# A change to a kernel

A Trainium2 kernel in raw Bass. Each change is traced through the code before it is run; then its result is given, and at the end why.

## The inputs

From the reference program:

~~~python
D_MODEL = 1024
BATCH = 1
SEQ = 256
DEPTH = 2
N_BRANCH = 4
MIX_W = 256
SGU_GROUPS = 4
SGU_CHUNK = 128
N_Q_HEADS = 4
N_KV_HEADS = 2
HEAD_DIM = 64
WINDOW = 128
ROT_DIM = HEAD_DIM // 4
ROPE_THETA = 500000.0
SHORT_CONV = 3
CONFORMER_CONV = 31
N_GROUPS = 4
EXPERTS_PER_GROUP = 4
N_EXPERTS = N_GROUPS * EXPERTS_PER_GROUP
TOP_K = 2
D_EXPERT = 256
EPS = 1e-6
IN_WIDTHS = (MIX_W, MIX_W,
             N_Q_HEADS * HEAD_DIM, N_KV_HEADS * HEAD_DIM, N_KV_HEADS * HEAD_DIM,
             MIX_W, MIX_W, MIX_W,
             MIX_W, MIX_W)
D_IN = sum(IN_WIDTHS)
kernel_name = 'hybrid_gated_branches_hier_moe'
_drawn_inputs = setup_inputs
def setup_inputs(seed: int = 0) -> dict:
    key = jax.random.key(seed)
    ks = jax.random.split(key, 32)
    L = DEPTH
    f32 = jnp.float32
    def nrm(k, shape, scale):
        return jax.random.normal(k, shape, dtype=f32) * scale
    def gain(k, shape):
        return 1.0 + nrm(k, shape, 0.02)
    return {
        'x': nrm(ks[0], (BATCH, SEQ, D_MODEL), 1.0),
        'positions': jnp.broadcast_to(jnp.arange(SEQ, dtype=jnp.int32)[None], (BATCH, SEQ)),
        'norm1_g': gain(ks[1], (L, D_MODEL)),
        'w_in': nrm(ks[2], (L, D_MODEL, D_IN), D_MODEL ** -0.5),
        'sgu_ln_g': gain(ks[3], (L, MIX_W)),
        'sgu_ln_b': nrm(ks[4], (L, MIX_W), 0.02),
        'sgu_w': nrm(ks[5], (L, SGU_GROUPS, SGU_CHUNK, SGU_CHUNK), SGU_CHUNK ** -0.5),
        'sgu_b': gain(ks[6], (L, SGU_GROUPS, SGU_CHUNK)),
        'q_norm_g': gain(ks[7], (L, HEAD_DIM)),
        'k_norm_g': gain(ks[8], (L, HEAD_DIM)),
        'sinks': nrm(ks[9], (L, N_Q_HEADS), 0.5),
        'conv3_w': nrm(ks[10], (L, SHORT_CONV, MIX_W), SHORT_CONV ** -0.5),
        'conv31_w': nrm(ks[11], (L, CONFORMER_CONV, MIX_W), CONFORMER_CONV ** -0.5),
        'conv31_b': nrm(ks[12], (L, MIX_W), 0.02),
        'cnorm_g': gain(ks[13], (L, MIX_W)),
        'cnorm_b': nrm(ks[14], (L, MIX_W), 0.02),
        'w_branch': nrm(ks[15], (L, N_BRANCH, MIX_W, D_MODEL), MIX_W ** -0.5),
        'w_gate': nrm(ks[16], (L, D_MODEL, N_BRANCH * D_MODEL), D_MODEL ** -0.5),
        'b_gate': nrm(ks[17], (L, N_BRANCH * D_MODEL), 0.02),
        'w_o': nrm(ks[18], (L, D_MODEL, D_MODEL), D_MODEL ** -0.5),
        'norm2_g': gain(ks[19], (L, D_MODEL)),
        'w_group': nrm(ks[20], (L, D_MODEL, N_GROUPS), D_MODEL ** -0.5),
        'b_group': nrm(ks[21], (L, N_GROUPS), 0.01),
        'w_expert': nrm(ks[22], (L, D_MODEL, N_EXPERTS), D_MODEL ** -0.5),
        'b_expert': nrm(ks[23], (L, N_EXPERTS), 0.01),
        'w_e_gate': nrm(ks[24], (L, N_EXPERTS, D_MODEL, D_EXPERT), D_MODEL ** -0.5),
        'w_e_up': nrm(ks[25], (L, N_EXPERTS, D_MODEL, D_EXPERT), D_MODEL ** -0.5),
        'w_e_down': nrm(ks[26], (L, N_EXPERTS, D_EXPERT, D_MODEL), D_EXPERT ** -0.5),
    }
def setup_inputs(seed=0):
    import zlib
    import numpy as np
    out = dict(_drawn_inputs(seed))
    spreads = {}
    factors = {'sgu_ln_g': 20.708,
     'sgu_ln_b': 13.836,
     'q_norm_g': 4.017,
     'k_norm_g': 6.623,
     'sinks': 69.518,
     'cnorm_g': 12.097,
     'cnorm_b': 12.986,
     'b_gate': 3.25,
     'b_group': 90.123,
     'b_expert': 20.924,
     'sgu_b': 5.951,
     'norm2_g': 3.518}
    for name, (base, spread) in spreads.items():
        noise = np.random.default_rng([zlib.crc32(name.encode()), seed]).standard_normal(out[name].shape)
        drawn = base * np.exp(spread * noise) if base else spread * noise
        out[name] = __import__('jax').numpy.asarray(drawn.astype(out[name].dtype))
    for name, factor in factors.items():
        out[name] = (out[name] * factor).astype(out[name].dtype)
    return out
~~~

## The kernel

This version passes the check below. Parts that the changes do not touch are left out, as marked.

~~~python
from contextlib import ExitStack
import numpy as np
import concourse.bass as bass
from concourse import mybir
F32 = mybir.dt.float32
F32R = mybir.dt.float32r
I32 = mybir.dt.int32
ALU = mybir.AluOpType
ACT = mybir.ActivationFunctionType
AX = mybir.AxisListType.X
P = 128
EPS = 1e-6
ROPE_THETA = 500000.0
NEG = -1.0e30
RAW = 4
PART = 4
UNIT = 2048
DMAS = 2
def trunk(nc, x_in, positions, norm1_g, w_in, sgu_ln_g, sgu_ln_b, sgu_w, sgu_b, q_norm_g, k_norm_g, sinks,
          conv3_w, conv31_w, conv31_b, cnorm_g, cnorm_b, w_branch, w_gate, b_gate, w_o,
          norm2_g, w_group, b_group, w_expert, b_expert, w_e_gate, w_e_up, w_e_down, out):
    DEPTH, D, D_IN = w_in.shape
    SEQ = x_in.shape[1]
    T = SEQ // P
    KT = D // P
    NBR, MIX = w_branch.shape[1], w_branch.shape[2]
    CT = MIX // P
# ... lines 28 to 31 left out
    NH = NQ + NKV
    ROT = HD // 4
    HALF = ROT // 2
    K3, K31 = conv3_w.shape[1], conv31_w.shape[1]
    NG = w_group.shape[2]
    NE = w_expert.shape[2]
    EPG = NE // NG
    F = w_e_gate.shape[3]
    FT = F // P
    NR = NG + NE
# ... lines 42 to 47 left out
               ("down", 1, 0), ("gu", 3, 0), ("gu", 3, 1), ("down", 2, 0), ("down", 3, 0)]
# ... lines 49 to 54 stand in the diff
        return UNIT // 2 if kind == "in_last" or (kind == "out" and h == 1) else UNIT
    class At:
        def __init__(self, l, passes, moe):
            self.l, self.passes, self.moe = l, passes, moe
        def unit(self, n):
            return (self.l + 1) * NA + self.passes * NM + n if self.moe else self.l * NA + self.passes * NM + n
        def ring(self, n):
            return self.unit(n) + 1
        def slot(self, n, ring):
            return n % ring
        def landed(self, n):
            layers = self.l + 1 if self.moe else self.l
            return 16 * DMAS * (layers * (NA // RAW) + self.passes * (NM // RAW) + n // RAW + 1)
    with ExitStack() as ctx:
# ... lines 69 to 78 left out
        xn = sb("xn", [P, T, KT, P])
        gates = sb("gates", [P, 8, T, 512])
        y_hi = sb("y_hi", [P, NBR, CT * SEQ], F32R)
        y_lo = sb("y_lo", [P, NBR, CT * SEQ], F32R)
# ... lines 83 to 87 left out
        bx = sb("bx", [P, CT, K3 - 1 + SEQ])
        dpad = sb("dpad", [P, CT, K31 - 1 + SEQ])
        d_sig = sb("d_sig", [P, CT, SEQ])
        d_acc = sb("d_acc", [P, CT, SEQ])
        y_tmp = sb("y_tmp", [P, CT * SEQ])
# ... lines 93 to 114 left out
        icol = sb("icol", [P, NG])
# ... lines 116 to 122 left out
        cos_sin = sb("cos_sin", [P, 2, T, HALF])
        ssq = sb("ssq", [P, T])
# ... lines 125 to 136 left out
        r1 = take(24 * T).rearrange("p (i t) -> p i t", t=T)
        r4 = take(12 * T * NG).rearrange("p (i t g) -> p i t g", t=T, g=NG)
        lg = take(T * NR).rearrange("p (t r) -> p t r", t=T)
        cmf = take(T * 8).rearrange("p (t m) -> p t m", t=T)
# ... lines 141 to 143 left out
        pr = take(T * NE).rearrange("p (t g e) -> p t g e", t=T, g=NG)
        cmr = sb("cmr", [P, T, 16], F32R)
        tab_f = sb("tab_f", [P, 3, 8])
        tab = sb("tab", [P, 3, 8], I32)
# ... lines 148 to 153 left out
        z_hi = y_lo[:, 2:4, :].rearrange("p a s -> p (a s)")
        z_lo = y_hi[:, 0:2, :].rearrange("p a s -> p (a s)")
# ... lines 156 to 163 left out
        sel = y_hi[:, 0:2, :].rearrange("p a s -> p (a s)").rearrange("p (t s) -> p t s", t=T)
        sel_t = y_hi[:, 2, 0:SEQ]
# ... lines 166 to 168 left out
        merged = xnf.rearrange("p (t d) -> p t d", t=T)
# ... lines 170 to 173 left out
        rope = p_flat[:, 1024:1024 + 4 * T * NH * HALF].rearrange("p (i t h j) -> p i t h j", i=4, t=T, h=NH)
# ... lines 175 to 177 left out
        posb = y_tmp[:, SEQ:2 * SEQ]
        yc_out = c_gate[:, :, :].rearrange("p c s -> p (c s)")
        dn = [y_tmp[:, 0:SEQ], y_tmp[:, SEQ:2 * SEQ], c_b[:, 0, :]]
        bank = [ctx.enter_context(nc.psum_tensor(f"bank{i}", [P, 512], F32)) for i in range(8)]
# ... lines 182 to 184 left out
        unit_used = sem("unit_used")
# ... lines 186 to 193 left out
        def S(name):
            if name not in names:
                names[name] = sem(name)
            return names[name]
# ... lines 198 to 204 left out
            def do(self, ins):
                ins.then_inc(self.s, 1)
                self.n += 1
                self.eng.wait_ge(self.s, self.base + self.n)
# ... lines 209 to 216 left out
        def _(sp):
# ... lines 218 to 247 left out
            def load(at, n, kind, i, h, l, e=None, table=False):
# ... lines 249 to 252 left out
                dst = raw[:, slot, :]
# ... lines 254 to 292 left out
            with sp.Fori(0, DEPTH) as l:
                before = sp.value_load(tab[0:1, 0, 7:8], min_val=0, max_val=DEPTH * (NG + 1))
# ... lines 295 to 302 left out
                with sp.Fori(NG - 1, npass) as p:
                    g = sp.value_load(tab[0:1, 0, bass.ds(p, 1)], min_val=0, max_val=NG - 1)
                    at = At(l, before + p, True)
                    for n, (kind, i, h) in enumerate(units_m):
                        load(at, n, kind, i, h, l, g * EPG + i)
                nxt = (l + 1) % DEPTH
                first_units(At(l + 1, before + npass, False), nxt)
# ... lines 310 to 320 stand in the diff
            sp.wait_ge(par_r, 16 * 5 * (DEPTH + 1))
            sp.wait_ge(stored, 16 * T)
# ... lines 323 to 386 left out
        def _(act):
            a = nc.scalar
            def hi(at, n):
                slot = at.slot(n, RAW)
                act.wait_ge(landed[slot], at.landed(n))
                act.wait_ge(unit_used, at.ring(n))
                w = width(n, at.moe)
# ... lines 394 to 418 stand in the diff
                    act.wait_ge(S("n1_t"), 4 * l + k // 2 + 1)
# ... lines 420 to 422 left out
                a.activation(bg_hi[:, :], bg_raw[:, :], ACT.Copy).then_inc(S("bg_hi_done"), 1)
# ... lines 424 to 427 left out
                for t in range(T):
                    last = a.activation(v_n[:, t, :], bank[1][:, MIX * t:MIX * t + MIX], ACT.Gelu_apprx_tanh,
                                        accum_out=v_mu[:, t:t + 1])
# ... lines 431 to 449 left out
                def gate(b):
                    used(at, G0 + 2 * b + 1)
                    for t in range(T):
                        if b == 6 and t == 0:
                            act.wait_ge(S("o_done"), l + 1)
                        a.activation(gates[:, b, t, :], bank[(2 * b + t + 1) % 4][:, :],
                                     ACT.Sigmoid).then_inc(S("gates_done"), 1)
# ... lines 457 to 466 left out
                for t in range(T):
                    for h in range(NQ):
                        a.activation(sc[t][:, h, :], sc[t][:, h, :], ACT.Exp, bias=st[:, 1, t, h:h + 1],
                                     accum_out=st[:, 2, t, h:h + 1]).then_inc(S("exp_done"), 1)
# ... lines 471 to 478 left out
                for i, b in enumerate((7, 4, 5)):
                    act.wait_ge(S("p_tp"), 3 * l + i + 1)
                    a.activation(p_t[:, 4 * i:4 * i + 4, :].rearrange("p a s -> p (a s)"), bank[b][:, :],
                                 ACT.Copy).then_inc(S("p_t_done"), 1)
                hi(at, 22)
                act.wait_ge(S("ya_done"), l + 1)
                a.activation(y_hi[:, 0, :], u_t[:, :], ACT.Copy).then_inc(S("y_hi_done"), 1)
                act.wait_ge(S("yc_done"), l + 1)
                a.activation(y_hi[:, 2, :], yc_out, ACT.Copy).then_inc(S("y_hi_done"), 1)
                hi(at, 23)
                gate(4)
# ... lines 490 to 516 stand in the diff
                    a.activation(h_hi[:, 2 * q:2 * q + 2, :].rearrange("p k s -> p (k s)"), bank[q][:, :],
                                 ACT.Copy).then_inc(S("m_hi_done"), 1)
# ... lines 519 to 523 left out
                for t in range(T):
                    act.wait_ge(S("x_mid"), 4 * l + 2 * t + 2)
                    a.activation(xn[:, t, :, :].rearrange("p k s -> p (k s)"), x[:, t, :], ACT.Square,
                                 accum_out=ssq[:, t:t + 1]).then_inc(S("n2_ssq"), 1)
                scale_rows(l, "n2", 0)
                for t in range(T):
# ... lines 530 to 533 left out
                    a.activation(xt_hi[:, t, :, :], xn[:, t, :, :], ACT.Copy).then_inc(S("xt_hi_done"), 1)
# ... lines 535 to 539 left out
                hi(at, 2)
# ... lines 541 to 557 stand in the diff
                    tile = act.value_load(tab[0:1, 1, bass.ds(p + 1, 1)], min_val=0, max_val=NG - 1)
                    PP = before + p
                    at = At(l, PP, True)
                    def silu(e):
                        act.wait_ge(unit_used, at.unit((1, 3, 6, 9)[e]) + PART + 1)
                        a.activation(sil[:, e % 2, :], bank[6 + e % 2][:, 0:F], ACT.Silu).then_inc(S("sil_done"), 1)
                    def hidden(e):
                        act.wait_ge(S("hid_tp"), EPG * PP + e + 1)
# ... lines 566 to 573 stand in the diff
                    silu(1)
# ... lines 575 to 583 left out
                    a.activation(g_hi[:, :, :], xg[:, :, bass.ds(tile * P, P)], ACT.Copy).then_inc(S("gp_hi"), 1)
                    hidden(3)
# ... lines 586 to 593 stand in the diff
        def _(dve):
            v = nc.vector
            step = Steps(dve, dve_step)
            def lo(at, n):
                slot, part = at.slot(n, RAW), at.slot(n, PART)
                dve.wait_ge(hi_done, at.unit(n) + 1)
                w = width(n, at.moe)
                v.tensor_tensor(w_lo[:, part, 0:w], raw[:, slot, 0:w], w_hi[:, part, 0:w].bitcast(F32),
                                ALU.subtract).then_inc(split_done, 1)
# ... lines 603 to 609 stand in the diff
            v.tensor_copy(bsel[:, 4:8, :].rearrange("p b s -> p (b s)"), bsel_f[0:16, 0:512]).then_inc(S("bsel_copied"), 1)
            dve.wait_ge(pos_loaded, 16)
            ang = rope[:, 0, 0:2, 0:2, :]
# ... lines 613 to 628 left out
                step.do(v.scalar_tensor_tensor(out=ang, in0=cyc, scalar=-c, in1=ang, op0=ALU.mult, op1=ALU.add))
# ... lines 630 to 641 stand in the diff
                v.tensor_scalar(ssq[:, :], ssq[:, :], 1.0 / D, EPS, ALU.mult, ALU.add).then_inc(S(n + "_ms"), 1)
            def scale_rows(l, n, t):
                dve.wait_ge(S(n + "_rs"), l + 1)
                v.tensor_scalar(xn[:, t, :, :], x[:, t, :].rearrange("q (p c) -> q c p", c=KT), rstd[:, t:t + 1], None,
# ... lines 646 to 653 stand in the diff
                at = At(l, before, False)
                rstd_input(l, "n1")
                scale_rows(l, "n1", 1)
# ... lines 657 to 686 left out
                v.tensor_tensor(v_n[:, :, :], v_n[:, :, :], bc(lnb[:, :], [P, T, MIX], 1), ALU.add).then_inc(S("vn_done"), 1)
# ... lines 688 to 691 left out
                step.do(v.tensor_reduce(qkss[:, :], qk[:, :, :, :].rearrange("p t h d -> p (t h) d"), AX, ALU.add))
                v.tensor_scalar(qkss[:, :], qkss[:, :], 1.0 / HD, EPS, ALU.mult, ALU.add).then_inc(S("qk_ms"), 1)
# ... lines 694 to 699 stand in the diff
                    step.do(v.tensor_tensor(qk[:, t, 0:NQ, :].rearrange("p (b a) d -> p a b d", a=2),
                                            qkin[:, t, 0:NQ, :].rearrange("p (a b) d -> p a b d", a=2),
                                            bc(rs[:, t, 0:NQ].rearrange("p (a b) -> p a b", a=2), [P, 2, 2, HD], 3),
# ... lines 703 to 716 left out
                used = lambda n: dve.wait_ge(unit_used, at.unit(n) + PART + 1)
# ... lines 718 to 793 left out
                for i, (src, n) in enumerate(((u_t[:, :], 0), (yc_out, 2))):
                    dve.wait_ge(S("y_hi_done"), 4 * l + i + 1)
                    v.tensor_tensor(y_lo[:, n, :], src, y_hi[:, n, :].bitcast(F32), ALU.subtract).then_inc(S("y_lo_done"), 1)
# ... lines 797 to 799 left out
                dve.wait_ge(S("y_hi_done"), 4 * l + 3)
                v.tensor_tensor(y_lo[:, 1, :], bank[6][:, :], y_hi[:, 1, :].bitcast(F32), ALU.subtract).then_inc(S("y_lo_done"), 1)
# ... lines 802 to 853 stand in the diff
                merge(2)
                lo(at, 32)
                merge(3)
                for q in range(4):
                    dve.wait_ge(S("m_hi_done"), 4 * l + q + 1)
                    v.tensor_tensor(h_lo[:, 2 * q:2 * q + 2, :].rearrange("p k s -> p (k s)"), bank[q][:, :],
                                    h_hi[:, 2 * q:2 * q + 2, :].rearrange("p k s -> p (k s)").bitcast(F32),
# ... lines 861 to 874 stand in the diff
                    v.tensor_tensor(xt_lo[:, t, :, :], xn[:, t, :, :], xt_hi[:, t, :, :].bitcast(F32),
                                    ALU.subtract).then_inc(S("xt_lo_done"), 1)
# ... lines 877 to 887 left out
                el = lg[:, :, NG:NR].rearrange("p t (g e) -> p t g e", g=NG)
                b4 = lambda ap: bc(ap, [P, T, NG], 2)
                wi = lambda i: bc(widx[:, i, :], [P, T, NG], 1)
                def first_max(dst, val, m, i):
                    step.do(v.tensor_reduce(m, val, AX, ALU.max))
                    step.do(v.tensor_tensor(dst, val, b4(m), ALU.is_equal))
                    step.do(v.tensor_tensor(dst, dst, wi(0), ALU.mult))
                    step.do(v.tensor_reduce(r1[:, i, :], dst, AX, ALU.max))
# ... lines 896 to 920 stand in the diff
                                               op0=ALU.mult, op1=ALU.add))
                step.do(v.scalar_tensor_tensor(out=r1[:, 16, :], in0=r1[:, 13, :], scalar=float(P), in1=rk,
# ... lines 923 to 927 left out
                step.do(v.tensor_tensor(pos, r1[:, 15, :], r1[:, 16, :], ALU.add))
                for t in range(T):
# ... lines 930 to 935 stand in the diff
                step.do(v.tensor_tensor(r1[:, 20, :], r1[:, 19, :], r1[:, 8, :], ALU.mult))
                step.do(v.tensor_tensor(r1[:, 19, :], r1[:, 19, :], r1[:, 10, :], ALU.mult))
# ... lines 938 to 942 left out
                v.tensor_tensor(cmf[:, :, 0:4], r4[:, 9], cmf[:, :, 4:8], ALU.subtract).then_inc(S("cmf_done"), 1)
                dve.wait_ge(S("cm_hi_done"), l + 1)
                v.tensor_tensor(cmr[:, :, 8:16], cmf[:, :, :], cmr[:, :, 0:8].bitcast(F32), ALU.subtract).then_inc(S("cm_lo_done"), 1)
# ... lines 946 to 954 left out
                v.tensor_copy(tab[:, :, :], tab_f[:, :, :]).then_inc(S("tab_ready"), 1)
                dve.wait_ge(S("posb_done"), l + 1)
                step.do(v.tensor_copy(posb[:, :], bank[3][:, 0:SEQ]))
                dve.wait_ge(S("cw_done"), l + 1)
                step.do(v.tensor_copy(cwf[:, :, :], bank[0][:, 0:NG * 16].rearrange("p (g n) -> p g n", g=NG)))
# ... lines 960 to 966 stand in the diff
                    v.tensor_scalar(xg[:, k, :], bank[4 + k % 4][:, :], g2[:, k:k + 1], None, ALU.mult).then_inc(S("g_dve"), 1)
                assert step.n == DVE_STEPS, ("dve steps of a layer", step.n)
                npass = dve.value_load(tab[0:1, 0, 6:7], min_val=NG, max_val=NG + 1)
                dve.wait_ge(S("gp_hi"), before + l + 1)
                v.tensor_tensor(g_lo[:, :, :], xg[:, :, 0:P], g_hi[:, :, :].bitcast(F32), ALU.subtract).then_inc(S("gp_lo"), 1)
                v.memset(sel_t.bitcast(F32), 0.0).then_inc(S("selt_done"), 1)
                with dve.Fori(0, npass) as p:
# ... lines 974 to 976 left out
                    PP = before + p
                    at = At(l, PP, True)
                    cwf2 = cwt.rearrange("p q e -> p (q e)")
                    def hidden(e):
                        dve.wait_ge(S("sil_done"), EPG * PP + e + 1)
# ... lines 982 to 984 left out
                    def hidden_lo(e):
                        dve.wait_ge(S("hd_hi_done"), EPG * PP + e + 1)
                        v.tensor_tensor(hd_lo[:, e % 2, :, :].rearrange("p f s -> p (f s)"), bank[6 + e % 2][:, 0:F],
# ... lines 988 to 995 stand in the diff
# ... lines 996 to 1005 left out
                    dve.wait_ge(S("gp_hi"), PP + l + 2)
                    v.tensor_tensor(g_lo[:, :, :], xg[:, :, bass.ds(tile_next * P, P)], g_hi[:, :, :].bitcast(F32),
                                    ALU.subtract).then_inc(S("gp_lo"), 1)
# ... lines 1009 to 1027 stand in the diff
            tp = nc.tensor.transpose
# ... lines 1029 to 1042 left out
            with pe.Fori(0, DEPTH) as l:
                before = pe.value_load(tab[0:1, 0, 7:8], min_val=0, max_val=DEPTH * (NG + 1))
# ... lines 1045 to 1099 left out
                def gate_block(b):
                    for t in range(T):
                        if b == 0 and t == 0:
                            pe.wait_ge(S("win_act"), 7 * l + 6)
                        elif b == 0:
                            pe.wait_ge(S("win_dve"), 2 * l + 1)
                        elif b == 1 and t == 0:
                            pe.wait_ge(S("win_dve"), 2 * l + 2)
                        elif b == 1:
                            pe.wait_ge(S("win_act"), 7 * l + 7)
                        else:
                            pe.wait_ge(S("gates_done"), 16 * l + 2 * (b - 2) + t + 1)
                        mm(bank[(2 * b + t + 1) % 4][:, :], bsel[:, b, :], bg[:, :], start=True, stop=False)
                    for h in range(2):
                        n = G0 + 2 * b + h
                        ready(at, n)
                        wp = parts(at, n, "p (c m) -> p c m", c=4)
                        for kk in range(4):
                            for t in range(T):
                                last = tokens((2 * b + t + 1) % 4, both(wp, kk), 4 * h + kk, t, False,
                                              4 * h + kk == KT - 1)
                        last.then_inc(unit_used, 1)
# ... lines 1122 to 1172 left out
                for h in range(NQ):
# ... lines 1174 to 1176 left out
                    mm(bank[6][r, o:o + P], vv(0), p_t[:, h, :], start=True, stop=True)
                    mm(bank[6][r, o + P:o + 2 * P], vv(0), p_t[:, 4 + 2 * h, :], start=True, stop=False)
# ... lines 1179 to 1204 stand in the diff
                        t, h = i // 2, i % 2
                        for c in range(CT):
                            last = three(bank[4 * (n % 2) + i][:, :],
# ... lines 1208 to 1220 stand in the diff
                    wp = parts(at, O0 + j, "p (c m) -> p c m", c=2)
# ... lines 1222 to 1246 left out
                pe.wait_ge(S("goh_done"), l + 1)
# ... lines 1248 to 1251 left out
                mm(bank[2][:, 2 * NG:3 * NG], ones[:, :], r4[:, 3, 1, :], start=False, stop=True).then_inc(S("rank_done"), 1)
                pe.wait_ge(S("sel_done"), T * (l + 1))
# ... lines 1254 to 1260 stand in the diff
                    last.then_inc(S("g_tp"), 1)
                    if k == 3:
# ... lines 1263 to 1276 stand in the diff
                       skip_group_check=True)
# ... lines 1278 to 1285 left out
                with pe.Fori(0, npass) as p:
                    PP = before + p
# ... lines 1288 to 1299 left out
                    def hidden_tp(e):
                        pe.wait_ge(S("hid_done"), EPG * PP + e + 1)
# ... lines 1302 to 1304 left out
                    def down(e, n):
                        ready(at, n)
# ... lines 1307 to 1312 stand in the diff
                        last.then_inc(unit_used, 1)
# ... lines 1314 to 1318 left out
                    pe.wait_ge(S("selt_done"), PP + l + 1)
# ... lines 1320 to 1349 left out
~~~

## The check

Each version is built for the chip and then run in the instruction-level simulator with its race detector on. The run must end, and the outputs must be finite and agree with the reference within bounds. A version can fail by a data race, a semaphore race, a deadlock, NaN or inf, wrong values, a read of memory that it has not written, or a refusal by the build. The simulator fills memory that was never written with NaN and refuses most reads of bytes that still belong to an earlier tile. The race detector takes semaphore waits and drains, with what follows from them, as order. Queue order serves between TensorE's matmuls and transposes, except in the row-tile case below; on another engine it does not order a compute instruction's write after an earlier compute instruction's read, whatever the distance. It also counts as data races, when nothing orders them, two engines on one PSUM bank and 32-partition quadrant, reads included; two matmuls from different row tiles of one tiling mode into one bank and quadrant; and two Pool instructions in which different Q7 cores both read or both write the same 16 partitions, the cores being counted from each operand's start partition. A wait on an engine's compute instruction covers its earlier compute instructions. Most reads of SBUF or PSUM bytes last written under another tensor's name are refused, padding included.

## Change 1, to the kernel above

~~~diff
--- before.py
+++ after.py
@@ -49,6 +49,7 @@
     NA, NM = len(units_a), len(units_m)
     assert all(n % r == 0 for n in (NA, NM) for r in (RAW, PART))
     G0, Y0, O0 = 10, 26, 30
+    GA = 6
     AHEAD = PART - 1
     def width(n, moe):
         kind, _, h = ("gu", 0, 0) if moe else units_a[n]
@@ -310,11 +311,11 @@
                 sp.wait_ge(S("x_mid"), 4 * (l + 1))
                 norm_gains(nxt)
                 mixer_parameters(nxt)
-                sp.wait_ge(S("g_dve"), 4 * (l + 1))
-                sp.wait_ge(S("g_act"), 4 * (l + 1))
+                sp.wait_ge(S("g_dve"), (KT - GA) * (l + 1))
+                sp.wait_ge(S("g_act"), GA * (l + 1))
                 router_parameters(nxt)
             for t in range(T):
-                sp.wait_ge(S("x_out"), 4 * (DEPTH - 1) + 2 * t + 2)
+                sp.wait_ge(S("x_out"), 2 * T * DEPTH + 2 * t + 2)
                 sp.dma_start(out[0, P * t:P * t + P, :], x[:, t, :]).then_inc(stored, 16)
             sp.wait_ge(par_a, 16 * 14 * (DEPTH + 1))
             sp.wait_ge(par_g, 16 * (DEPTH + 1))
@@ -394,25 +395,23 @@
                 a.activation(w_hi[:, at.slot(n, PART), 0:w], raw[:, slot, 0:w], ACT.Copy).then_inc(hi_done, 1)
             def used(at, n):
                 act.wait_ge(unit_used, at.unit(n) + PART + 1)
-            def sum_squares(l, n):
-                for t in range(T):
-                    a.activation(xn[:, t, :, :].rearrange("p k s -> p (k s)"), x[:, t, :], ACT.Square,
-                                 accum_out=ssq[:, t:t + 1]).then_inc(S(n + "_ssq"), 1)
             def scale_rows(l, n, t):
                 act.wait_ge(S(n + "_rs"), l + 1)
                 a.activation(xn[:, t, :, :], x[:, t, :].rearrange("q (p c) -> q c p", c=KT), ACT.Identity,
                              scale=rstd[:, t:t + 1]).then_inc(S(n + "_xa"), 1)
-            act.wait_ge(S("angles"), 1)
-            a.activation(cos_sin[:, :, :, :], rope[:, 0, 0:2, 0:2, :], ACT.Sin).then_inc(S("rope_ready"), 1)
             act.wait_ge(x_loaded, 16 * T)
             for n in range(AHEAD):
                 hi(At(0, 0, False), n)
+            act.wait_ge(S("angles"), 1)
+            a.activation(cos_sin[:, :, :, :], rope[:, 0, 0:2, 0:2, :], ACT.Sin).then_inc(S("rope_ready"), 1)
             act.wait_ge(S("tab_zero"), 1)
             with act.Fori(0, DEPTH) as l:
                 before = act.value_load(tab[0:1, 0, 7:8], min_val=0, max_val=DEPTH * (NG + 1))
                 at = At(l, before, False)
-                act.wait_ge(S("x_ready"), l + 1)
-                sum_squares(l, "n1")
+                for t in range(T):
+                    act.wait_ge(S("x_out"), 2 * T * l + 2 * t + 2)
+                    a.activation(xn[:, t, :, :].rearrange("p k s -> p (k s)"), x[:, t, :], ACT.Square,
+                                 accum_out=ssq[:, t:t + 1]).then_inc(S("n1_ssq"), 1)
                 scale_rows(l, "n1", 0)
                 act.wait_ge(par_g, 16 * (l + 1))
                 for k in range(KT):
@@ -490,27 +489,28 @@
                 act.wait_ge(S("o_done"), l + 1)
                 a.activation(y_hi[:, 1, :], bank[6][:, :], ACT.Copy).then_inc(S("y_hi_done"), 1)
                 hi(at, 24)
+                hi(at, 25)
                 gate(5)
+                hi(at, 26)
                 act.wait_ge(S("dc_done"), l + 1)
                 a.activation(d_sig[:, :, :].rearrange("p c s -> p (c s)"), d_acc[:, :, :].rearrange("p c s -> p (c s)"),
                              ACT.Square).then_inc(S("dsq_done"), 1)
+                hi(at, 27)
+                gate(6)
+                hi(at, 28)
+                gate(7)
+                hi(at, 29)
                 act.wait_ge(S("dv_done"), l + 1)
                 a.activation(dn[1], dn[0], ACT.Ln).then_inc(S("dln_done"), 1)
                 act.wait_ge(S("dln_done"), l + 1)
                 a.activation(dn[1], dn[1], ACT.Exp, scale=-0.5).then_inc(S("dr0_done"), 1)
-                hi(at, 25)
-                hi(at, 26)
-                hi(at, 27)
-                gate(6)
                 act.wait_ge(S("dx_done"), l + 1)
                 for c in range(CT):
                     a.activation(d_sig[:, c, :], d_acc[:, c, :], ACT.Silu, bias=cols[:, c, K31 + 2:K31 + 3],
                                  scale=cols[:, c, K31 + 1:K31 + 2]).then_inc(S("yd_done"), 1)
                 act.wait_ge(S("yd_done"), CT * (l + 1))
                 a.activation(y_hi[:, 3, :], d_sig[:, :, :].rearrange("p c s -> p (c s)"), ACT.Copy).then_inc(S("y_hi_done"), 1)
-                hi(at, 28)
-                gate(7)
-                for n in range(29, 33):
+                for n in range(30, 33):
                     hi(at, n)
                 for q in range(4):
                     act.wait_ge(S("m_tp"), 4 * l + q + 1)
@@ -541,17 +541,18 @@
                 act.wait_ge(S("gd_done"), l + 1)
                 a.activation(r4[:, 2, :, :].rearrange("p t g -> p (t g)"), r4[:, 1, :, :].rearrange("p t g -> p (t g)"),
                              ACT.Exp).then_inc(S("ge_done"), 1)
-                act.wait_ge(S("dm_done"), l + 1)
-                a.activation(r1[:, 8, :], r1[:, 7, :], ACT.Exp).then_inc(S("x2_done"), 1)
-                act.wait_ge(S("cmf_done"), l + 1)
-                a.activation(cmr[:, :, 0:8], cmf[:, :, :], ACT.Copy).then_inc(S("cm_hi_done"), 1)
-                for k in range(0, KT, 2):
+                for k in range(GA):
                     act.wait_ge(S("g_tp"), KT * l + k + 1)
                     a.activation(xg[:, k, :], bank[4 + k % 4][:, :], ACT.Identity,
                                  scale=g2[:, k:k + 1]).then_inc(S("g_act"), 1)
+                    if k == 3:
+                        act.wait_ge(S("dm_done"), l + 1)
+                        a.activation(r1[:, 8, :], r1[:, 7, :], ACT.Exp).then_inc(S("x2_done"), 1)
+                act.wait_ge(S("cmf_done"), l + 1)
+                a.activation(cmr[:, :, 0:8], cmf[:, :, :], ACT.Copy).then_inc(S("cm_hi_done"), 1)
                 act.wait_ge(S("tab_ready"), l + 1)
-                act.wait_ge(S("g_dve"), 4 * (l + 1))
-                act.wait_ge(S("g_act"), 4 * (l + 1))
+                act.wait_ge(S("g_dve"), (KT - GA) * (l + 1))
+                act.wait_ge(S("g_act"), GA * (l + 1))
                 npass = act.value_load(tab[0:1, 0, 6:7], min_val=NG, max_val=NG + 1)
                 a.activation(g_hi[:, :, :], xg[:, :, 0:P], ACT.Copy).then_inc(S("gp_hi"), 1)
                 with act.Fori(0, npass) as p:
@@ -566,8 +567,8 @@
                         a.activation(hd_hi[:, e % 2, :, :].rearrange("p f s -> p (f s)"), bank[6 + e % 2][:, 0:F],
                                      ACT.Copy).then_inc(S("hd_hi_done"), 1)
                     hi(at, 3)
+                    hi(at, 4)
                     silu(0)
-                    hi(at, 4)
                     hi(at, 5)
                     hidden(0)
                     hi(at, 6)
@@ -586,8 +587,11 @@
                     ahead = At(l, PP + 1, True)
                     hi(ahead, 0)
                     hi(ahead, 1)
-                    used(at, 11)
                     for h in range(2):
+                        if h == 0:
+                            act.wait_ge(S("y_bank"), PP + 1)
+                        else:
+                            used(at, 11)
                         a.activation(z_hi[:, 512 * h:512 * h + 512], bank[4 + h][:, :], ACT.Copy).then_inc(S("z_hi_done"), 1)
                     hi(ahead, 2)
         @block.vector
@@ -603,7 +607,10 @@
             def bc(ap, shape, axis):
                 return ap.unsqueeze(axis).to_broadcast(shape)
             v.memset(dpad[:, :, 0:K31 - 1], 0.0).then_inc(split_done, RAW)
-            v.memset(bx[:, :, 0:K3 - 1], 0.0).then_inc(unit_used, PART)
+            v.memset(bx[:, 0, 0:K3 - 1], 0.0).then_inc(unit_used, PART)
+            v.memset(bx[:, 1, 0:K3 - 1], 0.0).then_inc(S("x_out"), 2 * T)
+            step.do(v.memset(tab_f[:, :, :], 0.0))
+            v.tensor_copy(tab[:, :, :], tab_f[:, :, :]).then_inc(S("tab_zero"), 1)
             dve.wait_ge(pool_consts, 24)
             v.tensor_copy(bsel[:, 0:4, :].rearrange("p b s -> p (b s)"), bsel_f[0:16, 0:512]).then_inc(S("bsel_copied"), 1)
             dve.wait_ge(pool_consts, 27)
@@ -630,12 +637,8 @@
             step.do(v.tensor_scalar(ang[:, 0], ang[:, 0], float(np.float32(np.pi / 2)), None, ALU.add))
             pi = float(np.float32(3.1415925))
             v.tensor_scalar(ang, ang, pi, -pi, ALU.min, ALU.max).then_inc(S("angles"), 1)
-            n_first = step.n
-            dve.wait_ge(S("rope_ready"), 1)
-            step.do(v.memset(tab_f[:, :, :], 0.0))
             for i in range(3):
                 step.do(v.tensor_copy(tab_f[:, i, 0:NG], widx[:, 1, :]))
-            v.tensor_copy(tab[:, :, :], tab_f[:, :, :]).then_inc(S("tab_zero"), 1)
             n_first = step.n
             def rstd_input(l, n):
                 dve.wait_ge(S(n + "_ssq"), T * (l + 1))
@@ -646,8 +649,6 @@
                                 ALU.mult).then_inc(S(n + "_xd"), 1)
             for n in range(AHEAD):
                 lo(At(0, 0, False), n)
-            dve.wait_ge(S("tab_zero"), 1)
-            v.memset(y_tmp[:, 0:1], 0.0).then_inc(S("x_ready"), 1)
             with dve.Fori(0, DEPTH) as l:
                 before = dve.value_load(tab[0:1, 0, 7:8], min_val=0, max_val=DEPTH * (NG + 1))
                 step.at(n_first + DVE_STEPS * l)
@@ -694,6 +695,7 @@
                 lo(at, 8)
                 lo(at, 9)
                 lo(at, 10)
+                dve.wait_ge(S("rope_ready"), 1)
                 dve.wait_ge(S("qk_rs"), l + 1)
                 rs = qkrs[:, :].rearrange("p (t h) -> p t h", t=T)
                 for t in range(T):
@@ -802,52 +804,47 @@
                 lo(at, 24)
                 step.upto(step.n)
                 v.tensor_copy(c_b[:, 0, 0:1], d_acc[:, 0, 0:1]).then_inc(S("conv_done"), 1)
+                lo(at, 25)
+                lo(at, 26)
                 dve.wait_ge(S("dsum_done"), l + 1)
                 v.scalar_tensor_tensor(out=d_acc[:, :, :], in0=bc(bank[4][:, 0:SEQ], [P, CT, SEQ], 1), scalar=-1.0 / MIX,
                                        in1=d_acc[:, :, :], op0=ALU.mult, op1=ALU.add).then_inc(S("dc_done"), 1)
+                lo(at, 27)
+                lo(at, 28)
                 dve.wait_ge(S("dvar_done"), l + 1)
                 v.tensor_scalar(dn[0], bank[5][:, 0:SEQ], 1.0 / MIX, EPS, ALU.mult, ALU.add).then_inc(S("dv_done"), 1)
+                lo(at, 29)
                 dve.wait_ge(S("dr0_done"), l + 1)
                 step.do(v.tensor_tensor(dn[2], dn[1], dn[1], ALU.mult))
                 step.do(v.tensor_tensor(dn[2], dn[2], dn[0], ALU.mult))
                 step.do(v.tensor_scalar(dn[2], dn[2], -0.5, 1.5, ALU.mult, ALU.add))
                 step.do(v.tensor_tensor(dn[1], dn[1], dn[2], ALU.mult))
                 v.tensor_tensor(d_acc[:, :, :], d_acc[:, :, :], bc(dn[1], [P, CT, SEQ], 1), ALU.mult).then_inc(S("dx_done"), 1)
-                lo(at, 25)
-                lo(at, 26)
-                lo(at, 27)
-                dve.wait_ge(S("y_hi_done"), 4 * (l + 1))
-                v.tensor_tensor(y_lo[:, 3, :], d_sig[:, :, :].rearrange("p c s -> p (c s)"), y_hi[:, 3, :].bitcast(F32),
-                                ALU.subtract).then_inc(S("y_lo_done"), 1)
-                lo(at, 28)
-                lo(at, 29)
+                def conformer_low():
+                    dve.wait_ge(S("y_hi_done"), 4 * (l + 1))
+                    v.tensor_tensor(y_lo[:, 3, :], d_sig[:, :, :].rearrange("p c s -> p (c s)"),
+                                    y_hi[:, 3, :].bitcast(F32), ALU.subtract).then_inc(S("y_lo_done"), 1)
                 def merge(n):
                     dve.wait_ge(S("gates_done"), 16 * l + 4 * n + 4)
-                    for t in range(T):
-                        for h in range(2):
-                            i = 2 * t + h
-                            if i < 3:
-                                dve.wait_ge(S("y_job"), 12 * l + 3 * n + i + 1)
-                            else:
-                                used(Y0 + n)
-                            ps = bank[4 * (n % 2) + i][:, :]
-                            dst = merged[:, t, 512 * h:512 * h + 512]
-                            gt = gates[:, 2 * n + h, t, :]
-                            if n == 0:
-                                v.tensor_tensor(dst, ps, gt, ALU.mult).then_inc(S("y_evac"), 1)
-                            else:
-                                v.tensor_tensor(gt, ps, gt, ALU.mult).then_inc(S("y_evac"), 1)
-                    if n:
-                        dve.wait_ge(S("y_evac"), 16 * l + 4 * n + 4)
-                        for t in range(T):
-                            v.tensor_tensor(merged[:, t, :].rearrange("p (h n) -> p h n", h=2),
-                                            merged[:, t, :].rearrange("p (h n) -> p h n", h=2),
-                                            gates[:, 2 * n:2 * n + 2, t, :], ALU.add).then_inc(S("m_add"), 1)
-                        if n < NBR - 1:
-                            dve.wait_ge(S("m_add"), 6 * l + 2 * n)
-                    elif n == 0:
-                        dve.wait_ge(S("y_evac"), 16 * l + 4)
+                    for i in range(4):
+                        t, h = i // 2, i % 2
+                        if i < 3:
+                            dve.wait_ge(S("y_job"), 12 * l + 3 * n + i + 1)
+                        else:
+                            used(Y0 + n)
+                        ps = bank[4 * (n % 2) + i][:, :]
+                        dst = merged[:, t, 512 * h:512 * h + 512]
+                        gt = gates[:, 2 * n + h, t, :]
+                        if n == 0:
+                            v.tensor_tensor(dst, ps, gt, ALU.mult).then_inc(S("y_evac"), 1)
+                        else:
+                            v.tensor_tensor(gt, ps, gt, ALU.mult).then_inc(S("y_evac"), 1)
+                            dve.wait_ge(S("y_evac"), 16 * l + 4 * n + i + 1)
+                            if n > 1:
+                                dve.wait_ge(S("m_add"), 12 * l + 4 * (n - 2) + i + 1)
+                            v.tensor_tensor(dst, dst, gt, ALU.add).then_inc(S("m_add"), 1)
                 merge(0)
+                conformer_low()
                 lo(at, 30)
                 merge(1)
                 lo(at, 31)
@@ -861,14 +858,15 @@
                                     ALU.subtract).then_inc(S("m_lo_done"), 1)
                 for n in range(33, NA):
                     lo(at, n)
+                at_m = At(l, before, True)
+                lo(at_m, 0)
+                lo(at_m, 1)
                 used(NA - 1)
                 for i in range(4):
                     xs = x[:, i // 2, 512 * (i % 2):512 * (i % 2) + 512]
                     v.tensor_tensor(xs, bank[4 + i][:, :], xs, ALU.add).then_inc(S("x_mid"), 1)
-                at = At(l, before, True)
-                lo(at, 0)
+                at = at_m
                 rstd_input(l, "n2")
-                lo(at, 1)
                 scale_rows(l, "n2", 1)
                 for t in range(T):
                     dve.wait_ge(S("xt_hi_done"), T * l + t + 1)
@@ -896,25 +894,15 @@
                     step.do(v.tensor_tensor(dst, dst, b4(r1[:, i, :]), ALU.is_equal))
                 goh, gm = r4[:, 0], r1[:, 0]
                 first_max(goh, gl, gm, 1)
+                v.tensor_copy(r4[:, 3], goh).then_inc(S("goh_done"), 1)
                 v.tensor_tensor(r4[:, 1], gl, b4(gm), ALU.subtract).then_inc(S("gd_done"), 1)
-                v.tensor_copy(r4[:, 3], goh).then_inc(S("goh_done"), 1)
-                step.do(v.tensor_tensor(pr, el, bc(goh, [P, T, NG, EPG], 3), ALU.mult))
-                ein, oh1, e2, oh2 = r4[:, 4], r4[:, 5], r4[:, 6], r4[:, 7]
-                step.do(v.tensor_reduce(ein, pr.rearrange("p t g e -> p t e g"), AX, ALU.add))
-                first_max(oh1, ein, r1[:, 3], 4)
-                step.do(v.scalar_tensor_tensor(out=e2, in0=oh1, scalar=NEG, in1=ein, op0=ALU.mult, op1=ALU.add))
-                first_max(oh2, e2, r1[:, 5], 6)
-                v.tensor_tensor(r1[:, 7, :], r1[:, 5, :], r1[:, 3, :], ALU.subtract).then_inc(S("dm_done"), 1)
-                dve.wait_ge(S("ge_done"), l + 1)
-                step.do(v.tensor_reduce(r1[:, 9, :], r4[:, 2], AX, ALU.add))
-                step.do(v.reciprocal(r1[:, 10, :], r1[:, 9, :]))
+                for i, w in ((12, 1), (13, 2)):
+                    step.do(v.tensor_tensor(r4[:, 8], goh, wi(w), ALU.mult))
+                    step.do(v.tensor_reduce(r1[:, i, :], r4[:, 8], AX, ALU.add))
                 dve.wait_ge(S("rank_done"), l + 1)
                 step.do(v.tensor_tensor(r4[:, 8], bank[2][:, 0:T * NG].rearrange("p (t g) -> p t g", t=T), goh, ALU.mult))
                 step.do(v.tensor_reduce(r1[:, 11, :], r4[:, 8], AX, ALU.add))
                 step.do(v.tensor_copy(cnt[:, 0, :], bank[2][:, T * NG:T * NG + NG]))
-                for i, w in ((12, 1), (13, 2)):
-                    step.do(v.tensor_tensor(r4[:, 8], goh, wi(w), ALU.mult))
-                    step.do(v.tensor_reduce(r1[:, i, :], r4[:, 8], AX, ALU.add))
                 rk, ov = r1[:, 11, :], r1[:, 14, :]
                 step.do(v.tensor_scalar(ov, rk, float(P), None, ALU.is_ge))
                 step.do(v.scalar_tensor_tensor(out=r1[:, 15, :], in0=r1[:, 12, :], scalar=float(P), in1=rk,
@@ -930,6 +918,16 @@
                     v.tensor_scalar(sel[:, t, :], iota[:, :], r1[:, 17, t:t + 1], None, ALU.is_equal).then_inc(S("sel_done"), 1)
                 for t in range(T):
                     v.tensor_scalar(diag[:, t, :], ident[:, :], r1[:, 17, t:t + 1], None, ALU.mult).then_inc(S("diag_done"), 1)
+                step.do(v.tensor_tensor(pr, el, bc(goh, [P, T, NG, EPG], 3), ALU.mult))
+                ein, oh1, e2, oh2 = r4[:, 4], r4[:, 5], r4[:, 6], r4[:, 7]
+                step.do(v.tensor_reduce(ein, pr.rearrange("p t g e -> p t e g"), AX, ALU.add))
+                first_max(oh1, ein, r1[:, 3], 4)
+                step.do(v.scalar_tensor_tensor(out=e2, in0=oh1, scalar=NEG, in1=ein, op0=ALU.mult, op1=ALU.add))
+                first_max(oh2, e2, r1[:, 5], 6)
+                v.tensor_tensor(r1[:, 7, :], r1[:, 5, :], r1[:, 3, :], ALU.subtract).then_inc(S("dm_done"), 1)
+                dve.wait_ge(S("ge_done"), l + 1)
+                step.do(v.tensor_reduce(r1[:, 9, :], r4[:, 2], AX, ALU.add))
+                step.do(v.reciprocal(r1[:, 10, :], r1[:, 9, :]))
                 dve.wait_ge(S("x2_done"), l + 1)
                 step.do(v.tensor_scalar(r1[:, 18, :], r1[:, 8, :], 1.0, None, ALU.add))
                 step.do(v.reciprocal(r1[:, 19, :], r1[:, 18, :]))
@@ -960,7 +958,7 @@
                 step.do(v.tensor_tensor(cwt[:, :, :].rearrange("p (m g) e -> p g m e", m=2),
                                         cwf[:, :, 0:8].rearrange("p g (m e) -> p g m e", m=2),
                                         cwf[:, :, 8:16].rearrange("p g (m e) -> p g m e", m=2), ALU.add))
-                for k in range(1, KT, 2):
+                for k in range(GA, KT):
                     if k == KT - 1:
                         dve.wait_ge(S("tab_ready"), l + 1)
                     dve.wait_ge(S("g_tp"), KT * l + k + 1)
@@ -988,8 +986,8 @@
                                         hd_hi[:, e % 2, :, :].rearrange("p f s -> p (f s)").bitcast(F32),
                                         ALU.subtract).then_inc(S("hd_lo_done"), 1)
                     lo(at, 3)
+                    lo(at, 4)
                     hidden(0)
-                    lo(at, 4)
                     lo(at, 5)
                     hidden_lo(0)
                     lo(at, 6)
@@ -1009,19 +1007,20 @@
                     hidden_lo(3)
                     ahead = At(l, PP + 1, True)
                     lo(ahead, 0)
-                    lo(ahead, 1)
+                    dve.wait_ge(S("scattered"), PP + l + 1)
+                    v.tensor_scalar(sel_t, posb[:, :], icol[:, bass.ds(tile, 1)], None, ALU.is_equal)
                     for h in range(2):
                         dve.wait_ge(S("z_hi_done"), 2 * PP + h + 1)
-                        v.tensor_tensor(z_lo[:, 512 * h:512 * h + 512], bank[4 + h][:, :],
-                                        z_hi[:, 512 * h:512 * h + 512].bitcast(F32), ALU.subtract)
-                    v.tensor_scalar(sel_t, posb[:, :], icol[:, bass.ds(tile, 1)], None, ALU.is_equal).then_inc(S("selt_done"), 1)
+                        last = v.tensor_tensor(z_lo[:, 512 * h:512 * h + 512], bank[4 + h][:, :],
+                                               z_hi[:, 512 * h:512 * h + 512].bitcast(F32), ALU.subtract)
+                    last.then_inc(S("selt_done"), 1)
+                    lo(ahead, 1)
                     lo(ahead, 2)
                 dve.wait_ge(S("scattered"), before + npass + l + 1)
                 for i in range(4):
                     xs = x[:, i // 2, 512 * (i % 2):512 * (i % 2) + 512]
                     v.tensor_tensor(xs, bank[i][:, :], xs, ALU.add).then_inc(S("x_out"), 1)
-                dve.wait_ge(S("x_out"), 4 * (l + 1))
-                v.memset(y_tmp[:, 0:1], 0.0).then_inc(S("x_ready"), 1)
+                dve.wait_ge(S("x_out"), 2 * T * (l + 2))
         @block.tensor
         def _(pe):
             mm = nc.tensor.matmul
@@ -1179,26 +1178,28 @@
                     last = mm(bank[6][r, o + P:o + 2 * P], vv(1), p_t[:, 5 + 2 * h, :], start=False, stop=True)
                 last.then_inc(S("o_done"), 1)
                 gate_block(5)
+                gate_block(6)
                 pe.wait_ge(S("conv_done"), l + 1)
                 for c in range(CT):
                     last = mm(bank[4][:, 0:SEQ], ones[:, :], d_acc[:, c, :], start=c == 0, stop=c == CT - 1)
                 last.then_inc(S("dsum_done"), 1)
+                gate_block(7)
                 pe.wait_ge(S("dsq_done"), l + 1)
                 for c in range(CT):
                     last = mm(bank[5][:, 0:SEQ], ones[:, :], d_sig[:, c, :], start=c == 0, stop=c == CT - 1)
                 last.then_inc(S("dvar_done"), 1)
-                gate_block(6)
-                gate_block(7)
                 Y = [y_hi, y_lo]
                 for n in range(NBR):
                     if n == 0:
                         pe.wait_ge(S("gates_done"), 16 * (l + 1))
                         pe.wait_ge(S("y_lo_done"), 4 * l + 1)
                     elif n == 1:
-                        pe.wait_ge(S("y_lo_done"), 4 * (l + 1))
+                        pe.wait_ge(S("y_lo_done"), 4 * l + 3)
                         pe.wait_ge(S("dv_done"), l + 1)
                     else:
                         pe.wait_ge(S("y_evac"), 16 * l + 4 * (n - 1))
+                        if n == NBR - 1:
+                            pe.wait_ge(S("y_lo_done"), 4 * (l + 1))
                     ready(at, Y0 + n)
                     wp = parts(at, Y0 + n, "p (c m) -> p c m", c=CT)
                     for i in range(4):
@@ -1208,13 +1209,14 @@
                                          both(Y, n, slice(SEQ * c + P * t, SEQ * c + P * t + P)),
                                          both(wp, c, slice(512 * h, 512 * h + 512)), c == 0, c == CT - 1)
                         last.then_inc(S("y_job") if i < 3 else unit_used, 1)
-                pe.wait_ge(S("m_add"), 6 * (l + 1))
-                for k in range(KT):
-                    for t in range(T):
+                for t in range(T):
+                    for k in range(KT):
+                        if k % 4 == 0:
+                            pe.wait_ge(S("m_add"), 12 * l + 8 + 2 * t + k // 4 + 1)
                         c = 256 * (k % 2) + P * t
                         last = tp(bank[k // 2][:, c:c + P], merged[:, t, P * k:P * k + P], ident[:, :])
-                    if k % 2:
-                        last.then_inc(S("m_tp"), 1)
+                        if t == T - 1 and k % 2:
+                            last.then_inc(S("m_tp"), 1)
                 for j, (_, k0, tiles) in enumerate(units_a[O0:]):
                     pe.wait_ge(S("m_lo_done"), 4 * l + k0 // 2 + 1)
                     ready(at, O0 + j)
@@ -1254,7 +1256,7 @@
                 pe.wait_ge(S("xt_lo_done"), T * (l + 1))
                 for k in range(KT):
                     if k >= 4:
-                        pe.wait_ge(S("g_act") if k % 2 == 0 else S("g_dve"), 4 * l + (k - 4) // 2 + 1)
+                        pe.wait_ge(S("g_act"), GA * l + k - 4 + 1)
                     for i in range(2 * T):
                         last = mm(bank[4 + k % 4][:, :], (xt_hi, xt_lo)[i % 2][:, i // 2, k, :], sel[:, i // 2, :],
                                   start=i == 0, stop=i == 2 * T - 1)
@@ -1263,14 +1265,14 @@
                         pe.wait_ge(S("diag_done"), T * (l + 1))
                         mm(bank[3][:, 0:SEQ], ones[:, :], diag[:, :, :].rearrange("p t s -> p (t s)"), start=True,
                            stop=True).then_inc(S("posb_done"), 1)
-                        pe.wait_ge(S("cm_lo_done"), l + 1)
-                        for g in range(NG):
-                            for t in range(T):
-                                last = mm(bank[0][:, 16 * g:16 * g + 16], sel[:, t, P * g:P * g + P], cmr[:, t, :],
-                                          start=t == 0, stop=t == T - 1)
-                        last.then_inc(S("cw_done"), 1)
-                pe.wait_ge(S("g_act"), 4 * (l + 1))
-                pe.wait_ge(S("g_dve"), 4 * (l + 1))
+                    pe.wait_ge(S("cm_lo_done"), l + 1)
+                    for g in range(NG):
+                        for t in range(T):
+                            last = mm(bank[0][:, 16 * g:16 * g + 16], sel[:, t, P * g:P * g + P], cmr[:, t, :],
+                                      start=t == 0, stop=t == T - 1)
+                    last.then_inc(S("cw_done"), 1)
+                pe.wait_ge(S("g_act"), GA * (l + 1))
+                pe.wait_ge(S("g_dve"), (KT - GA) * (l + 1))
                 pe.wait_ge(S("tab_ready"), l + 1)
                 for i in range(4):
                     mm(bank[i][:, :], bsel[0:4, 4, :], bsel[0:4, 0:4, :].rearrange("p b s -> p (b s)"), start=True, stop=False,
@@ -1307,6 +1309,8 @@
                         pe.wait_ge(S("hd_lo_done"), EPG * PP + e + 1)
                         wp = parts(at, n, "p (c m) -> p c m", c=FT)
                         for h in range(2):
+                            if e == EPG - 1 and h == 1:
+                                last.then_inc(S("y_bank"), 1)
                             for f in range(FT):
                                 last = three(bank[4 + h][:, :], both(HD_, e % 2, f), both(wp, f, slice(512 * h, 512 * h + 512)),
                                              e == 0 and f == 0, e == EPG - 1 and f == FT - 1)
~~~

### Trace

1. Hunks in order.
 - `GA = 6` added.
 - SP: `g_dve`, `g_act` and `x_out` thresholds.
 - ACT start: `sum_squares` inlined, `x_ready` replaced by `x_out`, Sin after the first splits.
 - ACT mixer: `hi(25..29)` and gates 6, 7 move around the conformer norm.
 - ACT router: `xg` evacuation for k in 0..5, with `x2_done` and `cm_hi_done` placed after.
 - ACT pass: `hi(at, 4)` earlier, `y_bank` wait.
 - DVE start: `bx` memset split, `tab` zeroed early, `rope_ready` wait moved.
 - DVE mixer: `lo` order, `conformer_low`, `merge` with per-block `m_add`.
 - DVE router: rank before expert choice; `xg` for k 6, 7.
 - DVE pass: `sel_t` before `z_lo`.
 - PE: `gate_block` order, `y_lo_done` counts, transposes t-outer, `g_act` waits, cw matmuls re-indented, `y_bank` increment.

2. `x_out` counts. The memset adds 2*T = 4. ACT at l=0 waits 2 and 4, both met at once; at l=1 it waits 6 and 8, met by layer 0's four additions. SP waits 8+2 and 8+4; the final value is 4+8 = 12. The removed `x_ready` also followed `tab_zero`, but ACT still has `act.wait_ge(S("tab_zero"), 1)`. These counts agree.

3. Early `tab` zeroing. `step.do(v.memset(tab_f...))` waits for itself before the copy into `tab`. The later writes to `tab_f[:, i, 0:NG]` follow the angle code's `step.do` waits on the same semaphore, which cover the earlier copy. Entry 7 of `tab` is 0 at l=0, as `before` needs. `bx[:, 0, ...]` and `bx[:, 1, ...]` cover both c for CT = 2. DVE reads `cos_sin` after the new `rope_ready` wait. Closed.

4. Does the mixer order form a cycle? `unit_used` starts at 4, so `hi(n)` needs units 0..n-4 done.
 - `hi(26)` needs units 0..22. Unit 22 is the first of `gate_block(6)`, and its `lo(22)` comes earlier. PE runs that block before waiting for `conv_done`.
 - DVE reaches `lo(26)` after `conv_done`, so PE can compute dsum.
 - ACT: `dc_done`, Square, `hi(27)` (needs unit 23), `gate(6)`, then `hi(28)` needs unit 24 in `gate_block(7)`, whose splits 24 and 25 are ready on both engines.
 - `hi(29)` needs unit 25; `gate(7)` has it. PE then does dvar, DVE `dv_done` and `lo(29)`, ACT Ln.
 - `hi(30)` needs unit 26 (Y0), which needs `y_lo_done` 4l+1 and all gates, both available.
 No cycle here. dsum is in bank 4 and dvar in bank 5, while gates use banks 0 to 3.

5. `merge`. For n=1, i=0, the DVE waits `y_evac` 16l+5, which covers merge 0's write of `dst`. For n=2, i=3 it waits `m_add` 12l+4; for n=3, i=3, 12l+8. Total is 12 per layer. PE at t=0, k=0 waits 12l+9 and at t=1, k=4 waits 12l+12. The transposes write banks 0..3, last read by merge 2, which is before 12l+9. `m_tp` rises only at t=1 with odd k, four times. Job n=3 waits for `y_lo_done` 4(l+1), given by `conformer_low` after merge 0; job 1 waits only for three. Closed.

6. Router on DVE. `goh_done` is raised before the rank wait, and the rank matmul reads `r4[:, 3]`. `r4[:, 8]` is written and read under `step.do`. `sel_done` and `diag_done` now precede the expert choice, so PE can start the gather before `dm_done`. The expert chain then goes `dm_done`, `ge_done`, a wait for `x2_done`, and finally `cmf_done` and `cm_hi_done`.

7. ACT in that region. For k=0..5 it waits `g_tp` KT*l+k+1. After k=3 it waits `dm_done` and raises `x2_done`. Only after k=5, so after `g_tp` 8l+6, does it wait `cmf_done` and raise `cm_hi_done`. Does PE reach `g_tp` 8l+6 without `cm_lo_done`?

8. PE lines after the change, by indentation. Under `for k in range(KT):` (column 16) the body is at column 20. `last.then_inc(S("g_tp"), 1)` and `if k == 3:` sit at 20, and the `diag_done` wait and the bank 3 matmul at 24. The added `pe.wait_ge(S("cm_lo_done"), l + 1)`, `for g in range(NG):` and `last.then_inc(S("cw_done"), 1)` sit at column 20. The removed forms were at 24, inside the `if`. The following `g_act` wait is at 16. So the block is in the k loop and runs for every k, not after it.

9. By hand at l=0. PE k=0: four matmuls into bank 4, `g_tp` = 1. `k == 3` is false. PE waits `cm_lo_done` >= 1. DVE raises that only after `cm_hi_done` >= 1. ACT takes k=0 with `g_tp` 1, then at k=1 waits `g_tp` >= 2. PE would raise 2 only past its wait. DVE meanwhile waits for `x2_done`, which ACT gives after k=3 (`g_tp` 4). All three are stuck: PE on `cm_lo_done`, ACT on `g_tp`, DVE on `x2_done`. No other printed line raises `cm_lo_done` or `cm_hi_done`, and DVE's own line `dve.wait_ge(S("cm_hi_done"), l + 1)` stands before the increment.

10. Could the count already be met? `cm_lo_done` rises once a layer and starts at 0, so at l=0 the threshold 1 is unmet. The cycle is independent of timing.

11. Later places. `y_bank` is attached to the last h=0 matmul of bank 4; ACT then reads bank 4 while PE writes bank 5, a different bank. `z_lo` follows `z_hi_done`, and `selt_done` on the last subtract covers the `sel_t` write. The increments of `scattered` are in left-out lines. None of these is reached.

12. Weighing: the layer 0 mixer counts, banks and splits close, and the first certain fault is the cycle at the first trip of the gather loop in layer 0, on every schedule. The forecast is that the run stops for ever there, with PE, ACT and DVE waiting on each other.

Verdict before the run: it deadlocks (chance of passing: 2 in 100).

### Result

The version deadlocked.

~~~text
DeadlockException: Deadlock detected!
simulate(): machine quiescent with 46 timeline(s) still parked — deadlock:
  core 0 I-1029: parked on SemWait { wait: SyncWait { sync_type: semaphore, id: 123, ant_name: Some("n1_ms"), wait_mode: sem_ge_reg, wait_value: None, wait_reg: Some("Pool_tmp_1026") }, receive_overhead_ns: 35 }
  core 0 I-1479: parked on SemWait { wait: SyncWait { sync_type: semaphore, id: 167, ant_name: Some("g_tp"), wait_mode: sem_ge_reg, wait_value: None, wait_reg: Some("Activation_tmp_1476") }, receive_overhead_ns: 8 }
  core 0 I-2732: parked on SemWait { wait: SyncWait { sync_type: semaphore, id: 169, ant_name: Some("x2_done"), wait_mode: sem_ge_reg, wait_value: None, wait_reg: Some("DVE_tmp_1752") }, receive_overhead_ns: 7 }
  core 0 I-4438: parked on SemWait { wait: SyncWait { sync_type: semaphore, id: 208, ant_name: Some("cm_lo_done"), wait_mode: sem_ge_reg, wait_value: None, wait_reg: Some("PE_tmp_3075") }, receive_overhead_ns: 29 }
[cut]
~~~

## Trying a fix

Steps 8 and 9 found this fault: I-1479 parks ACT on `g_tp`, I-2732 DVE on `x2_done`, I-4438 PE on `cm_lo_done`. The re-indented block must leave the `k` loop altogether; back under `k == 3` it would still precede `g_tp` 6, which `cm_hi_done` needs.

~~~diff
--- before.py
+++ after.py
@@ -1266,10 +1266,10 @@
                         mm(bank[3][:, 0:SEQ], ones[:, :], diag[:, :, :].rearrange("p t s -> p (t s)"), start=True,
                            stop=True).then_inc(S("posb_done"), 1)
-                    pe.wait_ge(S("cm_lo_done"), l + 1)
-                    for g in range(NG):
-                        for t in range(T):
-                            last = mm(bank[0][:, 16 * g:16 * g + 16], sel[:, t, P * g:P * g + P], cmr[:, t, :],
-                                      start=t == 0, stop=t == T - 1)
-                    last.then_inc(S("cw_done"), 1)
+                pe.wait_ge(S("cm_lo_done"), l + 1)
+                for g in range(NG):
+                    for t in range(T):
+                        last = mm(bank[0][:, 16 * g:16 * g + 16], sel[:, t, P * g:P * g + P], cmr[:, t, :],
+                                  start=t == 0, stop=t == T - 1)
+                last.then_inc(S("cw_done"), 1)
                 pe.wait_ge(S("g_act"), GA * (l + 1))
                 pe.wait_ge(S("g_dve"), (KT - GA) * (l + 1))
~~~

PE now needs only `g_act` up to 6l+4 to raise all eight `g_tp`, so ACT passes `k` 3 and 5 and `cm_hi_done` follows. `cw_done` rises once a layer, before DVE takes `k` 6 and 7, and PE waits for `g_dve` only afterwards. The remaining risk is a second fault in the pass, where `y_bank` and the earlier `sel_t` write rest on left-out lines, or in the early `lo(at_m, 1)`. A pass is likely. Chance of passing: 84 in 100.

The patched version passed the check.

The run confirms that the patch cures the fault; it was not run on a chip. "must leave the `k` loop altogether" is too strong: under `k == 5`, `g_tp` 8l+6 is already raised. "needs only `g_act`" omits PE's `diag_done` wait at `k == 3`. The patch puts the `cw` matmuls behind gathers 6 and 7, which the fault did not require. No run tested `y_bank` or the early `sel_t` write alone.

## Why change 1 failed

The rule comes from the code: a semaphore wait can end only if the increment it counts does not itself lie behind that wait through other engines. Before the change, ACT waited for `dm_done` and `cmf_done` ahead of its `xg` loop, so neither `x2_done` nor `cm_hi_done` needed `g_tp`. A chip would hang as well (not run): the Trainium skill's page "Debugging Trainium Hangs" names an unsatisfiable set of semaphore waits.

The trace in hindsight. The forecast was right. Steps 8 and 9 decided it, and step 7 had already found the order that matters, `cm_hi_done` only after `g_tp` 8l+6. Step 1 is loose: `x2_done` is raised inside the `xg` loop after `k == 3`, as step 7 reads it, and only `cm_hi_done` follows the loop. The deadlock showed that layer 0's mixer was passed, which supports step 4, and the patched version's pass supports steps 2, 3, 5 and 11 in the simulator. Step 4 leans on left-out lines for `lo(22)`, and step 11 for the increments of `scattered`.

To carry over. When a change moves a wait or an increment, follow the awaited increment back through the other engines. Check that it needs nothing that comes behind the wait, such as a count that the same loop raises on a later trip.
